# New byte offsets for the four hidden-operand buffers (hidA_hi, hidA_lo, hidB_hi, hidB_lo) in the shared SBUF slab of the trunk kernel

A Trainium2 kernel in raw Bass, reviewed for correctness before it was run.

## The reference

~~~python
import numpy as np
import jax
import jax.numpy as jnp
from jax import lax
D_MODEL = 2048
BATCH = 1
SEQ = 256
DEPTH = 2
CHUNK = 64
RET_WIDTH = D_MODEL // 2
RET_HEADS = 4
RET_HEAD_DIM = RET_WIDTH // RET_HEADS
ROPE_BASE = 10000.0
RET_GN_EPS = 1e-5
RWKV_WIDTH = D_MODEL - RET_WIDTH
RWKV_HEAD_DIM = 64
RWKV_HEADS = RWKV_WIDTH // RWKV_HEAD_DIM
RWKV_LN_EPS = 64e-5
def _rwkv_lora_rank(mult, power):
    return max(32, int(round(mult * RWKV_WIDTH ** power / 32)) * 32)
DECAY_RANK = _rwkv_lora_rank(1.8, 0.5)
ICLR_RANK = _rwkv_lora_rank(1.8, 0.5)
VRES_RANK = _rwkv_lora_rank(1.3, 0.5)
GATE_RANK = _rwkv_lora_rank(0.6, 0.8)
RET_IN = 4 * RET_WIDTH
RWKV_IN = 3 * RWKV_WIDTH + DECAY_RANK + ICLR_RANK + GATE_RANK
EVEN_IN = RET_IN + RWKV_IN
LRU_WIDTH = D_MODEL
LRU_BLOCK = 256
LRU_BLOCKS = LRU_WIDTH // LRU_BLOCK
CONV_WIDTH = 4
LRU_C = 8.0
D_FF = 4 * D_MODEL
NORM_EPS = 1e-6
N_EVEN = (DEPTH + 1) // 2
N_ODD = DEPTH // 2
kernel_name = 'hybrid_retention_rwkv7_rglru_trunk'
def _rmsnorm(x, g):
    x32 = x.astype(jnp.float32)
    y = x32 * lax.rsqrt(jnp.mean(x32 * x32, axis=-1, keepdims=True) + NORM_EPS)
    return (y * g.astype(jnp.float32)).astype(x.dtype)
def _head_norm(y, eps):
    mu = jnp.mean(y, axis=-1, keepdims=True)
    var = jnp.mean(jnp.square(y - mu), axis=-1, keepdims=True)
    return (y - mu) * lax.rsqrt(var + eps)
def _split(z, sizes):
    return jnp.split(z, np.cumsum(sizes)[:-1].tolist(), axis=-1)
def _time_shift(z):
    return jnp.pad(z, ((0, 0), (1, 0), (0, 0)))[:, :-1]
def _rotary(t):
    T, d = t.shape[1], t.shape[-1]
    inv = 1.0 / (ROPE_BASE ** (jnp.arange(0, d, 2, dtype=jnp.float32) / d))
    ang = jnp.arange(T, dtype=jnp.float32)[:, None] * inv[None, :]
    cos = jnp.cos(ang)[None, :, None, :]
    sin = jnp.sin(ang)[None, :, None, :]
    t1, t2 = jnp.split(t, 2, axis=-1)
    return jnp.concatenate([t1 * cos - t2 * sin, t2 * cos + t1 * sin], axis=-1)
def _to_chunks(t):
    B, T, H, d = t.shape
    return t.reshape(B, T // CHUNK, CHUNK, H, d).transpose(1, 0, 3, 2, 4)
def _from_chunks(t):
    Nc, B, H, C, d = t.shape
    return t.transpose(1, 0, 3, 2, 4).reshape(B, Nc * C, H, d)
def _retention(q, k, v):
    B, _, H, dk = q.shape
    dv = v.shape[-1]
    log_g = jnp.log1p(-jnp.exp2(-5.0 - jnp.arange(H, dtype=jnp.float32)))
    pos = jnp.arange(CHUNK, dtype=jnp.float32)
    intra_decay = jnp.exp(log_g[:, None, None] * jnp.abs(pos[:, None] - pos[None, :]))
    q_decay = jnp.exp(log_g[:, None] * (pos + 1.0))[:, :, None]
    k_decay = jnp.exp(log_g[:, None] * (CHUNK - 1.0 - pos))[:, :, None]
    chunk_decay = jnp.exp(log_g * CHUNK)[:, None, None]
    def step(state, qkv):
        qc, kc, vc = qkv
        scores = jnp.einsum('bhnd,bhmd->bhnm', qc, kc) * intra_decay
        out = (jnp.einsum('bhnm,bhme->bhne', scores, vc)
               + jnp.einsum('bhnd,bhde->bhne', qc * q_decay, state))
        state = state * chunk_decay + jnp.einsum('bhmd,bhme->bhde', kc * k_decay, vc)
        return state, out
    s0 = jnp.zeros((B, H, dk, dv), jnp.float32)
    _, out = lax.scan(step, s0, (_to_chunks(q), _to_chunks(k), _to_chunks(v)))
    return _from_chunks(out)
def _rwkv7_scan(r, w, k, v, kk, a):
    B, T, H, N = r.shape
    def step(S, inp):
        r_t, w_t, k_t, v_t, kk_t, a_t = inp
        sa = jnp.einsum('bhvk,bhk->bhv', S, kk_t)
        S = (S * w_t[:, :, None, :]
             - jnp.einsum('bhv,bhk->bhvk', sa, kk_t * a_t)
             + jnp.einsum('bhv,bhk->bhvk', v_t, k_t))
        return S, jnp.einsum('bhvk,bhk->bhv', S, r_t)
    tm = lambda t: jnp.moveaxis(t, 1, 0)
    s0 = jnp.zeros((B, H, N, N), jnp.float32)
    _, y = lax.scan(step, s0, (tm(r), tm(w), tm(k), tm(v), tm(kk), tm(a)))
    return jnp.moveaxis(y, 0, 1)
def _even_mixer(h, w_in, w_out, mu, w0, w2, a0, a2, g2, k_k, k_a, r_k, lnx_w, lnx_b,
                v_first, v_res):
    B, T, _ = h.shape
    heads = lambda t, n: t.reshape(B, T, n, -1)
    z = (h @ w_in).astype(jnp.float32)
    z_ret, z_rw = z[..., :RET_IN], z[..., RET_IN:]
    q, k, v, g = _split(z_ret, [RET_WIDTH] * 4)
    q = _rotary(heads(q, RET_HEADS))
    k = _rotary(heads(k, RET_HEADS)) * (RET_HEAD_DIM ** -0.5)
    y_ret = _head_norm(_retention(q, k, heads(v, RET_HEADS)), RET_GN_EPS)
    out_ret = jax.nn.silu(g) * y_ret.reshape(B, T, RET_WIDTH)
    zs = z_rw + mu * (_time_shift(z_rw) - z_rw)
    r, kr, vr, wl, al, gl = _split(zs, [RWKV_WIDTH] * 3 + [DECAY_RANK, ICLR_RANK, GATE_RANK])
    decay = jnp.exp(-jnp.exp(-jax.nn.softplus(-(w0 + jnp.tanh(wl) @ w2)) - 0.5))
    iclr = jax.nn.sigmoid(a0 + al @ a2)
    gate = jax.nn.sigmoid(gl) @ g2
    if v_res is None:
        v_first = vr
    else:
        v0, v1, v2 = v_res
        vr = vr + (v_first - vr) * jax.nn.sigmoid(v0 + (vr @ v1) @ v2)
    kk = heads(kr * k_k, RWKV_HEADS)
    kk = kk / jnp.maximum(jnp.linalg.norm(kk, axis=-1, keepdims=True), 1e-12)
    kr = kr * (1.0 + (iclr - 1.0) * k_a)
    rh, kh, vh, wh, ah = [heads(t, RWKV_HEADS) for t in (r, kr, vr, decay, iclr)]
    y_rw = _rwkv7_scan(rh, wh, kh, vh, kk, ah)
    y_rw = _head_norm(y_rw, RWKV_LN_EPS).reshape(B, T, RWKV_WIDTH) * lnx_w + lnx_b
    bonus = (jnp.sum(rh * kh * r_k, axis=-1, keepdims=True) * vh).reshape(B, T, RWKV_WIDTH)
    out_rw = (y_rw + bonus) * gate
    mixed = jnp.concatenate([out_ret, out_rw], axis=-1).astype(h.dtype) @ w_out
    return mixed, v_first
def _linear_combine(left, right):
    a_l, b_l = left
    a_r, b_r = right
    return a_l * a_r, a_r * b_l + b_r
def _odd_mixer(h, w_in, conv_w, conv_b, gx_w, gx_b, ga_w, ga_b, lam, w_out):
    B, T, _ = h.shape
    z = (h @ w_in).astype(jnp.float32)
    y_br, x_br = jnp.split(z, 2, axis=-1)
    y_br = jax.nn.gelu(y_br, approximate=True)
    x_br = lax.conv_general_dilated(
        x_br, conv_w.astype(jnp.float32)[:, None, :], window_strides=(1,),
        padding=[(CONV_WIDTH - 1, 0)], dimension_numbers=('NWC', 'WIO', 'NWC'),
        feature_group_count=LRU_WIDTH) + conv_b
    xb = x_br.reshape(B, T, LRU_BLOCKS, LRU_BLOCK)
    gate_x = jax.nn.sigmoid(jnp.einsum('btni,nij->btnj', xb, gx_w).reshape(B, T, LRU_WIDTH) + gx_b)
    gate_a = jax.nn.sigmoid(jnp.einsum('btni,nij->btnj', xb, ga_w).reshape(B, T, LRU_WIDTH) + ga_b)
    log_a = -LRU_C * gate_a * jax.nn.softplus(-lam)
    a = jnp.exp(log_a)
    b = x_br * gate_x * jnp.sqrt(-jnp.expm1(2.0 * log_a))
    _, hs = lax.associative_scan(_linear_combine, (a, b), axis=1)
    return (y_br * hs).astype(h.dtype) @ w_out
def _sq_relu_mlp(h, w1, w2):
    return jnp.square(jax.nn.relu(h @ w1)) @ w2
def setup_inputs(seed: int = 0) -> dict:
    key = jax.random.key(seed)
    ks = iter(jax.random.split(key, 48))
    f32 = jnp.float32
    def normal(shape, scale):
        return jax.random.normal(next(ks), shape, f32) * scale
    def uniform(shape, lo, hi):
        return jax.random.uniform(next(ks), shape, f32, lo, hi)
    def gain(shape):
        return 1.0 + normal(shape, 0.02)
    NE1 = N_EVEN - 1
    ramp = jnp.linspace(0.0, 1.0, RWKV_WIDTH, dtype=f32)
    s = uniform((N_ODD, LRU_WIDTH), 0.9, 0.999) ** (1.0 / LRU_C)
    return {
        'x': normal((BATCH, SEQ, D_MODEL), 1.0),
        'ev_norm': gain((N_EVEN, D_MODEL)),
        'ev_w_in': normal((N_EVEN, D_MODEL, EVEN_IN), D_MODEL ** -0.5),
        'ev_w_out': normal((N_EVEN, RET_WIDTH + RWKV_WIDTH, D_MODEL), (RET_WIDTH + RWKV_WIDTH) ** -0.5),
        'rw_mu': uniform((N_EVEN, RWKV_IN), 0.2, 0.8),
        'rw_w0': -6.5 + 5.0 * ramp ** 0.85 + normal((N_EVEN, RWKV_WIDTH), 0.1),
        'rw_w2': normal((N_EVEN, DECAY_RANK, RWKV_WIDTH), 0.5 * DECAY_RANK ** -0.5),
        'rw_a0': normal((N_EVEN, RWKV_WIDTH), 0.1),
        'rw_a2': normal((N_EVEN, ICLR_RANK, RWKV_WIDTH), 0.5 * ICLR_RANK ** -0.5),
        'rw_g2': normal((N_EVEN, GATE_RANK, RWKV_WIDTH), GATE_RANK ** -0.5),
        'rw_k_k': 0.85 + normal((N_EVEN, RWKV_WIDTH), 0.02),
        'rw_k_a': 1.0 + normal((N_EVEN, RWKV_WIDTH), 0.02),
        'rw_r_k': -0.04 + normal((N_EVEN, RWKV_HEADS, RWKV_HEAD_DIM), 0.1),
        'rw_lnx_w': gain((N_EVEN, RWKV_WIDTH)),
        'rw_lnx_b': normal((N_EVEN, RWKV_WIDTH), 0.02),
        'rw_v0': 1.0 + normal((NE1, RWKV_WIDTH), 0.1),
        'rw_v1': normal((NE1, RWKV_WIDTH, VRES_RANK), RWKV_WIDTH ** -0.5),
        'rw_v2': normal((NE1, VRES_RANK, RWKV_WIDTH), 0.5 * VRES_RANK ** -0.5),
        'od_norm': gain((N_ODD, D_MODEL)),
        'od_w_in': normal((N_ODD, D_MODEL, 2 * LRU_WIDTH), D_MODEL ** -0.5),
        'od_conv_w': normal((N_ODD, CONV_WIDTH, LRU_WIDTH), CONV_WIDTH ** -0.5),
        'od_conv_b': normal((N_ODD, LRU_WIDTH), 0.02),
        'od_gx_w': normal((N_ODD, LRU_BLOCKS, LRU_BLOCK, LRU_BLOCK), LRU_BLOCK ** -0.5),
        'od_gx_b': normal((N_ODD, LRU_WIDTH), 0.02),
        'od_ga_w': normal((N_ODD, LRU_BLOCKS, LRU_BLOCK, LRU_BLOCK), LRU_BLOCK ** -0.5),
        'od_ga_b': normal((N_ODD, LRU_WIDTH), 0.02),
        'od_lam': jnp.log(s) - jnp.log1p(-s),
        'od_w_out': normal((N_ODD, LRU_WIDTH, D_MODEL), LRU_WIDTH ** -0.5),
        'ff_norm': gain((DEPTH, D_MODEL)),
        'ff_w1': normal((DEPTH, D_MODEL, D_FF), D_MODEL ** -0.5),
        'ff_w2': normal((DEPTH, D_FF, D_MODEL), D_FF ** -0.5),
        'final_norm': gain((D_MODEL,)),
    }
def reference(x, ev_norm, ev_w_in, ev_w_out, rw_mu, rw_w0, rw_w2, rw_a0, rw_a2, rw_g2,
              rw_k_k, rw_k_a, rw_r_k, rw_lnx_w, rw_lnx_b, rw_v0, rw_v1, rw_v2,
              od_norm, od_w_in, od_conv_w, od_conv_b, od_gx_w, od_gx_b, od_ga_w, od_ga_b,
              od_lam, od_w_out, ff_norm, ff_w1, ff_w2, final_norm):
    h = x
    v_first = None
    for layer in range(DEPTH):
        if layer % 2 == 0:
            e = layer // 2
            v_res = None if e == 0 else (rw_v0[e - 1], rw_v1[e - 1], rw_v2[e - 1])
            mix, v_first = _even_mixer(
                _rmsnorm(h, ev_norm[e]), ev_w_in[e], ev_w_out[e], rw_mu[e], rw_w0[e], rw_w2[e],
                rw_a0[e], rw_a2[e], rw_g2[e], rw_k_k[e], rw_k_a[e], rw_r_k[e],
                rw_lnx_w[e], rw_lnx_b[e], v_first, v_res)
        else:
            o = layer // 2
            mix = _odd_mixer(
                _rmsnorm(h, od_norm[o]), od_w_in[o], od_conv_w[o], od_conv_b[o],
                od_gx_w[o], od_gx_b[o], od_ga_w[o], od_ga_b[o], od_lam[o], od_w_out[o])
        h = h + mix
        h = h + _sq_relu_mlp(_rmsnorm(h, ff_norm[layer]), ff_w1[layer], ff_w2[layer])
    return _rmsnorm(h, final_norm)
_drawn_inputs = setup_inputs
def setup_inputs(seed=0):
    import zlib
    import numpy as np
    out = dict(_drawn_inputs(seed))
    spreads = {}
    factors = {'rw_w2': 4.131,
     'rw_a0': 3.375,
     'rw_k_k': 94.583,
     'rw_k_a': 6.277,
     'rw_lnx_w': 7.459,
     'rw_lnx_b': 5.472,
     'od_norm': 12.846,
     'od_gx_b': 25.037,
     'od_ga_b': 27.104,
     'final_norm': 23.826,
     'od_conv_b': 3.489,
     'ff_norm': 4.307}
    for name, (base, spread) in spreads.items():
        noise = np.random.default_rng([zlib.crc32(name.encode()), seed]).standard_normal(out[name].shape)
        drawn = base * np.exp(spread * noise) if base else spread * noise
        out[name] = jnp.asarray(drawn.astype(out[name].dtype))
    for name, factor in factors.items():
        out[name] = (out[name] * factor).astype(out[name].dtype)
    return out
~~~

## The kernel before

This version passed the check below.

Parts that the change does not touch are left out, as marked.

~~~python
from contextlib import ExitStack
import concourse.bass as bass
from concourse import mybir
ALU = mybir.AluOpType
ACT = mybir.ActivationFunctionType
AX_X = mybir.AxisListType.X
F32 = mybir.dt.float32
F32R = mybir.dt.float32r
P = 128
T = 256
HALVES = T // P
D = 2048
KT = D // P
WIDE = 512
UNITS = 8
KU = KT // UNITS
RING = 4
CHUNK = 64
NCHUNK = T // CHUNK
RET_W = 1024
RET_HEADS = 4
RW_BLOCKS = 8
LEVELS = 6
CONV = 4
SLAB = 212832
LORA_W = 288
FF = 8192
QUARTERS = FF // D
NORM_EPS = 1e-6
RET_EPS = 1e-5
RW_EPS = 64e-5
DECAY_C = 0.6065306597126334
LRU_C = 8.0
LRU_BLOCKS = 8
COLS = {}
for _name, _n in (("mu", 27), ("w0", 8), ("a0", 8), ("k_k", 8), ("k_a", 8), ("r_k", 8), ("lnx_w", 8), ("lnx_b", 8),
                  ("ev_norm", 16), ("ff_norm0", 16), ("od_norm", 16), ("ff_norm1", 16), ("conv_w", 64),
                  ("conv_b", 16), ("gx_b", 16), ("ga_b", 16), ("lam", 16)):
    COLS[_name] = (sum(n for _, n in COLS.values()), _n)
NPAR = sum(n for _, n in COLS.values())
CIDENT, CONES, CLEVEL, CSTRICT, CINCL, CSEG = 0, 128, 256, 256 + 128 * LEVELS, 384 + 128 * LEVELS, 448 + 128 * LEVELS
NCONST = CSEG + 256
def trunk(nc, x_in, params, consts, cossin, rdecay, ev_w_in, ev_w_out, rw_w2, rw_a2, rw_g2, od_w_in, gx_w, ga_w,
          od_w_out, ff_w1, ff_w2, final_norm, out):
    ctx = ExitStack()
    with ctx:
        def sb(name, shape, dt=F32, scope=ctx):
            return scope.enter_context(nc.sbuf_tensor(name, shape, dt))
        sems = {}
        def sem(name):
            if name not in sems:
                sems[name] = ctx.enter_context(nc.semaphore(name))
            return sems[name]
        def nbytes(shape):
            n = 4
            for v in shape[1:]:
                n *= v
            return -(-n // 32) * 32
        slab_start = -(-nc.sbuf_base // 32) * 32
        slab = sb("slab", [P, SLAB // 4])
        class Region:
            def __init__(self, at):
                self.at = at
            def __call__(self, name, shape, dt=F32):
                t = nc.alloc_sbuf_tensor_at(name, shape, dt, offset=slab_start + self.at)
                self.at += nbytes(shape)
                assert self.at <= SLAB, (name, self.at)
                return t
        lasting = Region(0)
        x = lasting("x", [P, HALVES, D])
        xT_hi = lasting("xT_hi", [P, KT, T], F32R)
        xT_lo = lasting("xT_lo", [P, KT, T], F32R)
        raw = lasting("raw", [P, RING, KU, WIDE])
        w_hi = lasting("w_hi", [P, RING, KU, WIDE], F32R)
        w_lo = lasting("w_lo", [P, RING, KU, WIDE], F32R)
        HALF = KT // 2 * T * 4
        low, shared_end = lasting.at, lasting.at + 93568
        lasting = Region(shared_end)
        par = lasting("par", [P, NPAR])
        con = lasting("con", [P, NCONST])
        ssq = lasting("ssq", [P, 4, HALVES])
        rstd = lasting("rstd", [P, HALVES])
        lam = lasting("lam", [P, 6, KT])
        stg = lasting("stg", [P, 2, HALVES, WIDE])
        junk = lasting("junk", [P, WIDE])
        ident = con[:, CIDENT:CIDENT + P]
        at_a = Region(low)
        hidA_hi, hidA_lo = (at_a(n, [P, KT // 2, T], F32R) for n in ("hidA_hi", "hidA_lo"))
        at_b = Region(low + 4 * HALF)
        hidB_hi, hidB_lo = (at_b(n, [P, KT // 2, T], F32R) for n in ("hidB_hi", "hidB_lo"))
        early = Region(low)
        ret_tok = early("ret_tok", [P, 8, HALVES, WIDE])
        z = early("z", [P, 3 * RW_BLOCKS, T])
        rw = Region(early.at)
        lora_in = rw("lora_in", [P, 4, T])
        lora_w = rw("lora_w", [P, 3, P])
        half_bias = rw("half_bias", [P, 2, RW_BLOCKS])
        rw_matrices = rw.at
        def diagonal(name):
            return rw(name, [P, NCHUNK, P])
        v_bd, beta_bd, key_bd, kappa_bd = (diagonal(n) for n in ("v_bd", "beta_bd", "key_bd", "kappa_bd"))
        v_tok, key_tok, beta_tok = (diagonal(n) for n in ("v_tok", "key_tok", "beta_tok"))
        level_a, inv_t, seen_v = (diagonal(n) for n in ("level_a", "inv_t", "seen_v"))
        seen_y = rw("seen_y", [P, 2, NCHUNK, CHUNK])
        state = rw("state", [P, 2, P])
        scaled, rhs_u, u_bd = (rw(n, [P, P]) for n in ("scaled", "rhs_u", "u_bd"))
        decay = rw("decay", [P, NCHUNK, CHUNK + 1])
        decay_end = rw("decay_end", [P, NCHUNK])
        extra = rw("extra", [P, 4, T])
        rt = Region(rw_matrices)
        qT, kT = rt("qT", [P, 8, T]), rt("kT", [P, 8, T])
        table_d = rt("table_d", [P, RET_HEADS, HALVES, T])
        scores = rt("scores", [P, 2, HALVES, T])
        rstat, rmean, rdev = (rw("rstat", [P, HALVES, 6]), rw("rmean", [P, RET_HEADS, HALVES, 2]),
                              rw("rdev", [P, RET_HEADS, HALVES]))
        od_a = Region(low)
        gate_a = od_a("gate_a", [P, KT, T])
        od_b = Region(low + 4 * HALF)
        gate_x = od_b("gate_x", [P, KT, T])
        x_rest = Region(low + 2 * HALF)
        conv = x_rest("conv", [P, KT, T])
        x_raw = od_b("x_raw", [P, KT, T + CONV - 1])
        gate_w = od_b("gate_w", [P, 2, 2, 2, T])
        gate_t = od_b("gate_t", [P, KT, T])
        acc = [ctx.enter_context(nc.psum_tensor(f"acc{i}", [P, WIDE], F32)) for i in range(4)]
        tp = [ctx.enter_context(nc.psum_tensor(f"tp{i}", [P, WIDE], F32)) for i in range(4)]
        def pcol(name, k):
            return par[:, COLS[name][0] + k:COLS[name][0] + k + 1]
        def xT(kt):
            return xT_hi[:, kt, :], xT_lo[:, kt, :]
        def hid(kt):
            a, b = (hidA_hi, hidA_lo) if kt < KT // 2 else (hidB_hi, hidB_lo)
            return a[:, kt % (KT // 2), :], b[:, kt % (KT // 2), :]
        raw_landed = [sem(f"raw_landed{i}") for i in range(RING)]
        hi_ready, lo_ready, unit_used = sem("hi_ready"), sem("lo_ready"), sem("unit_used")
        t_done = [sem("t_done0"), sem("t_done1")]
        x_landed = [sem(f"x_landed{k}") for k in range(4)]
        x_updated, ssq_done = sem("x_updated"), sem("ssq_done")
        stg_written, squared, t_hi, lhs_ready, z_ready = (sem("stg_written"), sem("squared"), sem("t_hi"),
                                                         sem("lhs_ready"), sem("z_ready"))
        var_ready, std_ready, rstd_ready = sem("var_ready"), sem("std_ready"), sem("rstd_ready")
        def wait_count(eng, s, value):
            if not isinstance(value, int) or value > 0:
                eng.wait_ge(s, value)
        def load_unit(sp, n, j, w, row0, col0, wide=WIDE):
            wait_count(sp, lo_ready, 8 * n + j - RING + 1)
            src = w[bass.ds(row0 + j * KU * P, KU * P), bass.ds(col0, wide)].rearrange("(k p) n -> p k n", p=P)
            sp.dma_start(raw[:, j % RING, :, 0:wide], src).then_inc(raw_landed[j % RING], 16)
        def split_hi(act, n, j, wide=WIDE):
            act.wait_ge(raw_landed[j % RING], 16 * (2 * n + j // RING + 1))
            wait_count(act, unit_used, 8 * n + j - RING + 1)
            act.activation(w_hi[:, j % RING, :, 0:wide], raw[:, j % RING, :, 0:wide], ACT.Copy).then_inc(hi_ready, 1)
        def split_lo(dve, n, j, wide=WIDE):
            dve.wait_ge(hi_ready, 8 * n + j + 1)
            dve.tensor_tensor(w_lo[:, j % RING, :, 0:wide], raw[:, j % RING, :, 0:wide],
                              w_hi[:, j % RING, :, 0:wide], ALU.subtract).then_inc(lo_ready, 1)
        def multiply_part(pe, n, part, lhs, bank, wide=WIDE):
            j, kt, h = part // 4, part // 2, part % 2
            if part % 4 == 0:
                pe.wait_ge(lo_ready, 8 * n + j + 1)
            hi, lo = lhs(kt)
            o, tok = acc[2 * bank + h][:, 0:wide], slice(h * P, (h + 1) * P)
            wh, wl = w_hi[:, j % RING, kt % KU, 0:wide], w_lo[:, j % RING, kt % KU, 0:wide]
            nc.tensor.matmul(o, hi[:, tok], wh, start=(kt == 0), stop=False)
            nc.tensor.matmul(o, hi[:, tok], wl, start=False, stop=False)
            last = nc.tensor.matmul(o, lo[:, tok], wh, start=False, stop=(kt == KT - 1))
            if part % 4 == 3:
                last.then_inc(unit_used, 1)
        def multiply_unit(pe, n, j, lhs, bank, wide=WIDE):
            for part in range(4 * j, 4 * j + 4):
                multiply_part(pe, n, part, lhs, bank, wide)
        def sp_group(sp, g, w, row0, col0, side=None):
            for j in range(UNITS):
                row = row0 + (D // 2 if j < UNITS // 2 else -(D // 2)) if g.get("swap") else row0
                load_unit(sp, g["n"], j, w, row, col0, g["wide"])
                if side:
                    side("sp", sp, j)
        def pe_group(pe, g, lhs, prev=None, side=None):
            if g["free"]:
                pe.wait_ge(*g["free"])
            for j in range(UNITS):
                if j == 2 and prev:
                    pe_post(pe, prev)
                if callable(g["need"]):
                    g["need"](pe, j)
                elif g["need"] is not None and j in (0, 6):
                    pe.wait_ge(lhs_ready, g["need"][j // 6])
                multiply_unit(pe, g["n"], j, lhs, g["bank"], g["wide"])
                if side:
                    side("pe", pe, j)
        def act_group(act, g, prev=None, side=None):
            for j in range(UNITS):
                split_hi(act, g["n"], j, g["wide"])
                if j == 2 and prev:
                    act_evacuate(act, prev)
                if j == 5 and prev:
                    act_after_transpose(act, prev)
                if side:
                    side("act", act, j)
        def dve_group(dve, g, prev=None, side=None):
            for j in range(UNITS):
                split_lo(dve, g["n"], j, g["wide"])
                if j == 2 and prev:
                    dve_evacuate(dve, prev)
                if j == 5 and prev:
                    dve_after_transpose(dve, prev)
                if j == 7 and prev:
                    dve_finish_norm(dve, prev)
                if side:
                    side("dve", dve, j)
        def act_evacuate(act, g):
            if g["post"] in ("square", "z"):
                act.wait_ge(unit_used, 8 * (g["n"] + 1))
                act.wait_ge(rstd_ready, g["norm"])
                wait_count(act, t_done[g["bank"]], g["tused"])
                for h in range(HALVES):
                    last = act.activation(stg[:, g["bank"], h, 0:g["wide"]], acc[2 * g["bank"] + h][:, 0:g["wide"]],
                                          g.get("func", ACT.Relu if g["post"] == "square" else ACT.Copy),
                                          scale=rstd[:, h:h + 1])
                    last.then_inc(stg_written, 1)
        def pool_square(pool, g):
            pool.wait_ge(stg_written, 2 * g["stg"] + 2)
            s = stg[:, g["bank"], :, :]
            pool.tensor_tensor(s, s, s, ALU.mult).then_inc(squared, 1)
        def pe_post(pe, g):
            b = g["bank"]
            if g["post"] == "x":
                if not g["transposed"]:
                    return
                if g.get("loaded"):
                    pe.wait_ge(x_landed[g["col"] // WIDE], 16)
                else:
                    pe.wait_ge(x_updated, g["xu"] + 1)
                src = lambda h, c: x[:, h, g["col"] + c * P:g["col"] + (c + 1) * P]
            else:
                if g["post"] == "square":
                    pe.wait_ge(squared, g["hid"] + 1)
                else:
                    pe.wait_ge(stg_written, 2 * g["stg"] + 2)
                src = lambda h, c: stg[:, b, h, c * P:min((c + 1) * P, g["wide"])]
            if g["tp"]:
                pe.wait_ge(*g["tp"])
            for c in range(-(-g["wide"] // P)):
                for h in range(HALVES):
                    s = src(h, c)
                    last = nc.tensor.transpose(tp[2 * b + c // 2][0:s.shape[1], (c % 2) * T + h * P:(c % 2) * T + (h + 1) * P],
                                               s, ident)
            last.then_inc(t_done[b], 1)
        def act_squares(act, g, col):
            for h in range(HALVES):
                if g.get("loaded"):
                    act.wait_ge(x_landed[col // WIDE], 16)
                else:
                    act.wait_ge(x_updated, g["xu"] + 1)
                wait_count(act, ssq_done, HALVES * g["xs"] + h)
                act.activation(junk[:, :], x[:, h, col:col + WIDE], ACT.Square,
                               accum_out=ssq[:, col // WIDE, h:h + 1]).then_inc(ssq_done, 1)
        def act_deviation_of_x(act, g):
            act.wait_ge(var_ready, 2 * g["norm"])
            act.activation(rstd[:, :], rstd[:, :], ACT.Sqrt).then_inc(std_ready, 1)
        def dve_variance_of_x(dve, g):
            dve.wait_ge(ssq_done, HALVES * (g["xs"] + 1))
            dve.tensor_reduce(rstd[:, :], ssq[:, :, :].rearrange("p g h -> p h g"), AX_X, ALU.add).then_inc(var_ready, 1)
            dve.wait_ge(var_ready, 2 * g["norm"] - 1)
            dve.tensor_scalar(rstd[:, :], rstd[:, :], 1.0 / D, NORM_EPS, ALU.mult, ALU.add).then_inc(var_ready, 1)
        def act_after_transpose(act, g):
            b = g["bank"]
            if g["post"] == "x" and g.get("summed", True):
                if not g.get("loaded"):
                    act_squares(act, g, g["col"])
                if g["transposed"]:
                    act.wait_ge(t_done[b], g["tused"] + 1)
                    for c in range(4):
                        kt = g["col"] // P + c
                        act.activation(xT_hi[:, kt, :], tp[2 * b + c // 2][:, (c % 2) * T:(c % 2 + 1) * T], ACT.Copy,
                                       scale=pcol(g["gain"], kt)).then_inc(t_hi, 1)
                if g["col"] == 3 * WIDE and not g.get("loaded"):
                    act_deviation_of_x(act, g)
            if g["post"] == "square":
                act.wait_ge(t_done[b], g["tused"] + 1)
                for c in range(2):
                    t = (hidA_hi if g["g"] < 2 else hidB_hi)[:, (4 * g["g"] + 2 * c) % 8:(4 * g["g"] + 2 * c) % 8 + 2, :]
                    act.activation(t, tp[2 * b + c][:, :].rearrange("p (c t) -> p c t", c=2), ACT.Copy).then_inc(t_hi, 1)
        def dve_evacuate(dve, g):
            if g["post"] == "x" and not g.get("loaded"):
                dve.wait_ge(unit_used, 8 * (g["n"] + 1))
                for h in range(HALVES):
                    xs = x[:, h, g["col"]:g["col"] + WIDE]
                    last = dve.tensor_tensor(xs, acc[2 * g["bank"] + h][:, :], xs, ALU.add)
                last.then_inc(x_updated, 1)
        def dve_after_transpose(dve, g):
# ... lines 292 to 302 left out
            if g["post"] == "square":
                for c in range(2):
                    k = (4 * g["g"] + 2 * c) % 8
                    a, l = (hidA_hi, hidA_lo) if g["g"] < 2 else (hidB_hi, hidB_lo)
                    dve.wait_ge(t_hi, g["thi"] + c + 1)
                    dve.tensor_tensor(l[:, k:k + 2, :], tp[2 * b + c][:, :].rearrange("p (c t) -> p c t", c=2),
# ... lines 309 to 394 left out
        LORA = dict(n=0, bank=0, post="z", wide=LORA_W, free=None, need=(12, 16), tused=2, stg=0, norm=1,
# ... lines 396 to 403 left out
        RET_IN = 4 * RET_W
        RET_N, RET_STG = 7, 7
# ... lines 406 to 416 left out
        HEADS = ((slice(0, 64), slice(0, 64)), (slice(64, 128), slice(64, 128)))
        R_BLOCK, K_BLOCK, V_BLOCK = 0, RW_BLOCKS, 2 * RW_BLOCKS
# ... lines 419 to 581 left out
        def act_result_hi(act, n):
            act.wait_ge(sem("gated"), n + 1)
            act.activation(hidB_hi[:, bass.ds(n, 1), :].rearrange("p o t -> p (o t)"), cen_t, ACT.Copy).then_inc(sem("rw_hi"), 1)
        def dve_result_lo(dve, n):
            dve.wait_ge(sem("rw_hi"), n + 1)
            dve.tensor_tensor(hidB_lo[:, bass.ds(n, 1), :].rearrange("p o t -> p (o t)"), cen_t,
                              hidB_hi[:, bass.ds(n, 1), :].rearrange("p o t -> p (o t)"), ALU.subtract)\
               .then_inc(sem("rw_split"), 1)
            dve.wait_ge(sem("rw_split"), n + 1)
# ... lines 591 to 903 left out
        def rwkv(role, eng, parts):
            LAST = RW_BLOCKS - 1
# ... lines 906 to 969 left out
        RET_DONE = 2 * (RET_STG + 8)
        LAST = RW_BLOCKS - 1
        QK_BANKS = ((2, 3), (0, 1), (2, 3), (0, 1))
        OUT_BANKS = (tp[2], tp[3], tp[0], tp[1])
        SCORE_BANKS = (acc[3], acc[2], acc[3], acc[2])
        Y_BANKS = (acc[2], acc[3], tp[2], tp[3])
        def y_ret(h, half=None):
            return qT[:, 2 * h:2 * h + 2, :] if half is None else qT[:, 2 * h + half, :]
        def retention(role, eng, g, w):
# ... lines 979 to 990 left out
            elif role == "dve":
# ... lines 992 to 1040 left out
                for h in range(RET_HEADS):
                    once(eng, "ret_hi", h + 1)
                    eng.tensor_tensor(hidA_lo[:, 2 * h:2 * h + 2, :], Y_BANKS[h][:, :].rearrange("p (c t) -> p c t", c=2),
                                      hidA_hi[:, 2 * h:2 * h + 2, :], ALU.subtract).then_inc(sem("ret_split"), 1)
                split_lo(eng, n, 7)
            elif role == "act":
# ... lines 1047 to 1070 left out
                for h in range(RET_HEADS):
                    once(eng, "y_turned", h + 1)
                    eng.activation(hidA_hi[:, 2 * h:2 * h + 2, :], Y_BANKS[h][:, :].rearrange("p (c t) -> p c t", c=2),
                                   ACT.Copy).then_inc(sem("ret_hi"), 1)
                split_hi(eng, n, 7)
# ... lines 1076 to 1144 left out
        C_EVEN_OUT = dict(n=15, tused=(6, 5), xu=0, xs=4, thi=16, lhs=16, norm=1)
        def mixed(kt):
            return hid((kt + KT // 2) % KT)
        def even_out_group(k):
            return dict(residual(C_EVEN_OUT, k, "ff_norm0"), swap=True, need=None,
# ... lines 1150 to 1168 left out
        C_ODD = after_mlp(C_MLP0, "od_norm")
        ODD_STG, ODD_Z = C_ODD["stg"], 14
# ... lines 1171 to 1189 left out
        def prepare_lambda(role, eng):
            src = par[:, COLS["lam"][0]:COLS["lam"][0] + KT]
            a, e, zz, z2, q, out8 = (lam[:, i, :] for i in range(6))
            if role == "dve":
# ... lines 1194 to 1213 left out
        def odd_conv(dve, n, taps):
            for i in taps:
                j = CONV - 1 - i
                for b in (2 * n, 2 * n + 1):
                    view, tap = x_raw[:, b, j:j + T], par[:, COLS["conv_w"][0] + KT * j + b:COLS["conv_w"][0] + KT * j + b + 1]
                    if i == 0:
                        ins = dve.tensor_scalar(conv[:, b, :], view, tap, pcol("conv_b", b), ALU.mult, ALU.add)
# ... lines 1221 to 1253 left out
        def odd_product(role, eng, k):
            a, c = ((hidA_hi, hidA_lo) if k < 2 else (hidB_hi, hidB_lo)), 4 * (k % 2)
            if role == "pool":
                once(eng, "scanned", k + 1)
# ... lines 1258 to 1343 left out
        C_ODD_OUT = dict(C_ODD, n=C_ODD["n"] + 8, tused=[t + 4 for t in C_ODD["tused"]])
# ... lines 1345 to 1347 left out
        C_END = after_mlp(C_MLP1, None)
# ... lines 1349 to 1457 left out
def kernel(**inputs):
# ... lines 1459 to 1479 left out
    args = {k: nc.dram_tensor(f"in_{k}", v.shape, mybir.dt.from_np(v.dtype), kind="ExternalInput").ap()
            for k, v in arrays.items()}
    out = nc.dram_tensor("out", (T, D), F32, kind="ExternalOutput").ap()
# ... lines 1483 to 1486 left out
~~~

## The change

The four split fp32r operand buffers used to sit back to back in two pairs inside the shared part of the slab. Each now gets its own `Region`, with a small skew: 1024 bytes before `hidA_lo`, 256 before `hidB_hi`, and a further 64 before `hidB_lo`. The high and low halves of an operand then no longer start at matching power-of-two offsets. Shapes, dtypes and the instruction streams stay as they were.

~~~diff
--- before.py
+++ after.py
@@ -83,12 +83,12 @@
         lam = lasting("lam", [P, 6, KT])
         stg = lasting("stg", [P, 2, HALVES, WIDE])
         junk = lasting("junk", [P, WIDE])
         ident = con[:, CIDENT:CIDENT + P]
-        at_a = Region(low)
-        hidA_hi, hidA_lo = (at_a(n, [P, KT // 2, T], F32R) for n in ("hidA_hi", "hidA_lo"))
-        at_b = Region(low + 4 * HALF)
-        hidB_hi, hidB_lo = (at_b(n, [P, KT // 2, T], F32R) for n in ("hidB_hi", "hidB_lo"))
+        hidA_hi = Region(low)("hidA_hi", [P, KT // 2, T], F32R)
+        hidA_lo = Region(low + HALF + 1024)("hidA_lo", [P, KT // 2, T], F32R)
+        hidB_hi = Region(low + 4 * HALF + 256)("hidB_hi", [P, KT // 2, T], F32R)
+        hidB_lo = Region(low + 5 * HALF + 256 + 64)("hidB_lo", [P, KT // 2, T], F32R)
         early = Region(low)
         ret_tok = early("ret_tok", [P, 8, HALVES, WIDE])
         z = early("z", [P, 3 * RW_BLOCKS, T])
         rw = Region(early.at)
~~~

## The check

The check is the build for the chip, then a run in the instruction-level simulator with its race detector on. The run must end, and the outputs must be finite and agree with the reference within bounds. The ways it can end:

A. it passes
B. a data race: two accesses to the same memory (SBUF, PSUM or DRAM) that nothing orders, a PSUM bank conflict among them
C. a semaphore race: a wait that different increments can meet, or an increment or clear that is not ordered with a wait and can change what the wait sees
D. deadlock or hang: instructions wait on each other for ever, whether the build finds the cycle, the simulator stops, or the run times out
E. NaN or inf turns up in an output or on the way
F. wrong values: finite, but they differ from the reference by more than the check allows
G. a read of memory that was never written or still holds another tile's data, or an access out of bounds
H. the build refuses the kernel: no space, an operand or instruction that the hardware rules do not allow, or a check of the builder such as low-precision accumulation
I. the chip stops the program with an error

## The review, before the run

**Offsets.** `HALF` = 8·256·4 = 8192 bytes. The ranges below are bytes per partition, counted from `low`.

| Buffer | Before | After |
|---|---|---|
| `hidA_hi` | 0–8192 | 0–8192 |
| `hidA_lo` | 8192–16384 | 9216–17408 |
| `hidB_hi` | 32768–40960 | 33024–41216 |
| `hidB_lo` | 40960–49152 | 41280–49472 |

The four do not overlap each other. All stay below 93568, where `par` begins. Every start is a multiple of 32, so fp32r alignment holds. The `SLAB` assert passes: `low` = 98304, `shared_end` = 191872, and the last buffer ends at 209568. `alloc_sbuf_tensor_at` already allowed overlapping tenants, so a build refusal is unlikely.

**Semaphore counts.** No wait or increment changes, so no new deadlock or semaphore race can come from counting. PSUM banks are untouched.

**Other tenants.** The old offsets were matched to what else lives in this space.
- `ret_tok` covers 0–32768.
- `z` covers 32768–57344, in 1024-byte blocks: r in blocks 0–7, k in 8–15, v in 16–23.
- In the odd layer, `gate_a` covers 0–16384, `conv` 16384–32768, `gate_x` 32768–49152, and `x_raw` 49152–65728.

**RWKV results over `z` (least trusted).** `act_result_hi` writes `hidB_hi[:, bass.ds(n, 1), :]` and `dve_result_lo` writes `hidB_lo[:, bass.ds(n, 1), :]`, once per block.
- Before, hi block n was exactly r block n, and lo block n was exactly k block n. Both belong to the head pair just finished.
- Now hi block n runs from 33024 + 1024n. Its last 256 bytes are columns 0–63 of r block n+1.
- Lo block n runs from 41280 + 1024n. Its last 320 bytes are columns 0–79 of k block n+1.
- For n = 0..6 those columns belong to a block whose recurrence is still to come. The visible working buffers (`key_bd`, `kappa_bd`, `extra`) are single.
- If trip n+1 also rewrites r or k in place, it damages the tail of result n as well.

**What orders the two.** ACT waits on `gated`. DVE waits on `rw_hi` and then on its own `rw_split`. So DVE's later reads are ordered. Pool, ACT and PE entering trip n+1 had no need to wait for `rw_split` of block n before touching z block n+1, because the bytes were disjoint. ACT in particular leaves `act_result_hi` while DVE is still writing the low half. An early read of k block n+1 by another engine is therefore probably unordered against that write. The body of `rwkv` is not shown, so this is likely and not proved. If every reader happens to sit behind DVE's wait, those reads are ordered.

**Further overlaps.**
- `hidA_lo` block 7 covers the first 1024 bytes of `ret_tok` group 4, which is v of head 0, half 0. It is written after `ret_hi` reaches 4. That follows PE's last turn, so PE's earlier reads precede it; this looks safe.
- The same block covers `conv` block 0. The product of quarter 1 writes it, probably after quarter 0 has used it.
- `hidB_lo` block 7 reaches 320 bytes into `x_raw` block 0, including its three padding columns. Any early clear of that padding during the first MLP is now unordered with hidden writes and PE reads.
- `hidB_lo` blocks 0–3 reach into `gate_x` block 12, which may still be needed by the last quarter of `odd_product`.

**Numerics and uninitialised reads.** The stray bytes are written and finite, so NaN is unlikely. Replacing k by a rounding residue for 80 of 256 tokens would exceed any sensible bound. Passing would need r and k of block n+1 consumed before result n is written.

The overlap looks certain; what remains open is whether the detector reports an unordered pair. With several engines crossing trips independently and several other shifted overlaps, an unordered pair is slightly more likely.

A 4%, B 52%, C 1%, D 1%, E 2%, F 37%, G 2%, H 1%, I 0%.

Forecast: B

## The result

The version failed with a data race.

~~~text
RaceCondition: Single-core race (core 0)
WRITE(hidB_lo_65) without proper synchronization with prior op READ(gate_x_97) which is DVE instruction #1221, but this WRITE is only synchronized with DVE instructions through #1220.
Prior Instruction I-7117 : DVE TensorScalarPtr wait:S[restarts_set]>=4 out=[dt.float32@gate_t_101_set+3072:[[4096, 128], [1, 1024]]] in=[dt.float32@conv_98_set+3072:[[4096, 128], [1, 1024]], 0, dt.float32@gate_x_97_set+3072:[[4096, 128], [1, 1024]]] op0=AluOpType.mult reverse0=False op1=AluOpType.add reverse1=False apply_transpose=False is_tensor_scalar_addr=False is_scalar_tensor_tensor=True is_tensor_tensor_scan=True negate_second_output=False  update:S[scanned]++1
Current Instruction I-7131 : DVE TensorTensor wait:S[odd_hi]>=3 out=[dt.float32r@hidB_lo_65_set:[[2048, 128], [1, 1024]]] in=[dt.float32@gate_t_101_set+2048:[[4096, 128], [1, 1024]], dt.float32r@hidB_hi_64_set:[[2048, 128], [1, 1024]]] op=AluOpType.subtract  update:S[odd_split]++1
~~~

## The repair

A later version passed the same check. Against the failing version:

~~~diff
--- before.py
+++ after.py
@@ -65,35 +65,38 @@
                 t = nc.alloc_sbuf_tensor_at(name, shape, dt, offset=slab_start + self.at)
                 self.at += nbytes(shape)
                 assert self.at <= SLAB, (name, self.at)
                 return t
         lasting = Region(0)
         x = lasting("x", [P, HALVES, D])
         xT_hi = lasting("xT_hi", [P, KT, T], F32R)
         xT_lo = lasting("xT_lo", [P, KT, T], F32R)
         raw = lasting("raw", [P, RING, KU, WIDE])
+        lasting.at += 64
         w_hi = lasting("w_hi", [P, RING, KU, WIDE], F32R)
+        lasting.at += 192
         w_lo = lasting("w_lo", [P, RING, KU, WIDE], F32R)
         HALF = KT // 2 * T * 4
-        low, shared_end = lasting.at, lasting.at + 93568
+        low = -(-lasting.at // 2048) * 2048
+        shared_end = low + 93568
         lasting = Region(shared_end)
         par = lasting("par", [P, NPAR])
         con = lasting("con", [P, NCONST])
         ssq = lasting("ssq", [P, 4, HALVES])
         rstd = lasting("rstd", [P, HALVES])
         lam = lasting("lam", [P, 6, KT])
         stg = lasting("stg", [P, 2, HALVES, WIDE])
         junk = lasting("junk", [P, WIDE])
         ident = con[:, CIDENT:CIDENT + P]
-        hidA_hi = Region(low)("hidA_hi", [P, KT // 2, T], F32R)
-        hidA_lo = Region(low + HALF + 1024)("hidA_lo", [P, KT // 2, T], F32R)
-        hidB_hi = Region(low + 4 * HALF + 256)("hidB_hi", [P, KT // 2, T], F32R)
-        hidB_lo = Region(low + 5 * HALF + 256 + 64)("hidB_lo", [P, KT // 2, T], F32R)
+        at_a = Region(low)
+        hidA_hi, hidA_lo = (at_a(n, [P, KT // 2, T], F32R) for n in ("hidA_hi", "hidA_lo"))
+        at_b = Region(low + 4 * HALF)
+        hidB_hi, hidB_lo = (at_b(n, [P, KT // 2, T], F32R) for n in ("hidB_hi", "hidB_lo"))
         early = Region(low)
         ret_tok = early("ret_tok", [P, 8, HALVES, WIDE])
         z = early("z", [P, 3 * RW_BLOCKS, T])
         rw = Region(early.at)
         lora_in = rw("lora_in", [P, 4, T])
         lora_w = rw("lora_w", [P, 3, P])
         half_bias = rw("half_bias", [P, 2, RW_BLOCKS])
         rw_matrices = rw.at
         def diagonal(name):
~~~

## Which parts matter

Each of these was run through the same check:

- only the part of the repair at lines 74 to 77 (from `w_hi = lasting("w_hi", [P, RING, KU, WIDE], F32R)`) of the failing version: failed with a data race, as before
- only the part of the repair at lines 87 to 90 (from `hidA_hi = Region(low)("hidA_hi", [P, KT // 2, T], F32R)`) of the failing version: passed the check

## Why

The fault is `hidB_lo` under its new offset, `Region(low + 5 * HALF + 256 + 64)`. It conflicts with `gate_x`, which starts at `low + 4 * HALF`. `HALF` is 8192, and the byte offsets below count from `low`, per partition.

**The overlap.** `gate_x` starts at 32768, and each block is 1024 bytes. The prior instruction reads `gate_x_97_set+3072`, 1024 elements, which is blocks 12 to 15, bytes 45056 to 49152. The current instruction writes `hidB_lo_65_set`, 1024 elements from its start, which is blocks 0 to 3.

- Before the change `hidB_lo` began at 40960, so these blocks ended at 45056, exactly where that read begins.
- After the change it begins at 41280, so they end at 45376.
- The shared bytes are 45056 to 45376. These 320 bytes are the first 80 columns of `gate_x` block 12.

**The order.** Quarters of four blocks are counted from 0.

- The write is the low half of quarter 2: it takes `gate_t` at +2048 and waits for `odd_hi>=3`.
- The read belongs to the scan of quarter 3: its offsets are +3072, it waits for `restarts_set>=4`, and it increments `scanned`.
- In `odd_product`, Pool waits by `once(eng, "scanned", k + 1)`. For k = 2 that is 3, so it covers the scans of quarters 0 to 2 only.
- The steps from Pool to `odd_hi` are left out above, but the message agrees: the write is ordered with DVE through #1220, and the quarter-3 scan is #1221.
- Both instructions run on DVE and the scan comes first in program order. The detector still wants a semaphore wait between them, and none covers the scan.

**Why the old layout held.** `hidB_lo` blocks 0 to 3 lay exactly on `gate_x` blocks 8 to 11, which are quarter 2. The third increment of `scanned` releases just those bytes. Blocks 4 to 7 lay exactly on quarter 3, which the fourth increment releases. The skew shifted the buffer against these release units while the waits stayed the same.

**The repair.** The part at lines 87 to 90 puts the four buffers in two back-to-back pairs, from `low` and from `low + 4 * HALF`. Alone it passed. It cures the fault rather than silencing the check, because the write no longer touches bytes of quarter 3.

The part at lines 74 to 77 adds 64 bytes before `w_hi` and 192 before `w_lo` and rounds `low` up to 2048. Alone it failed with a data race. By arithmetic `low` goes from 98304 to 100352, and every buffer placed relative to `low` moves with it, so the 320-byte overlap stays. This part has nothing to do with the fault.

**Not settled.** The skewed `hidB_hi` and `hidB_lo` also reach into r and k of the next `z` block in the RWKV part. The reported race is in the odd layer, and no value comparison is shown. Whether the `z` overlap spoils values is therefore open. Since only the whole group of four offsets was tried, no run shows whether the 1024 or 256 skew alone would fail. By the ranges, any positive shift of `hidB_lo` within a quarter would reach quarter 3 (not run).

## On a chip

For the reported pair, harm looks unlikely: both instructions go through the one in-order DVE queue, and the scan should read those 80 columns at its start while the subtract writes them at its end. This is inferred from the access patterns. The Trainium skill's VectorE page reports stale same-engine read-after-write without a semaphore but measures no write-after-read, and whether the other shifted overlaps would corrupt values on a chip is not shown.

## The review in hindsight

The letter and the general cause were right. The deciding step was to set the new ranges against the other tenants instead of only against each other: "The old offsets were matched to what else lives in this space." The exact buffers are in the review: "`hidB_lo` blocks 0–3 reach into `gate_x` block 12, which may still be needed by the last quarter of `odd_product`."

That entry was left last and hedged, while the RWKV overlap over `z` was named as the least trusted place. The report came from the odd layer. The count that would have raised it was within reach: with `c` set to `4 * (k % 2)`, blocks 0 to 3 of `hidB_lo` belong to k = 2. The shown Pool wait `once(eng, "scanned", k + 1)` then covers only three scans, while block 12 belongs to the fourth quarter. That the reader is the scan itself, on DVE, stands in lines left out above.

The RWKV passage looks for a race between DVE and another engine; DVE's wait there on its own `rw_split` comes after the write, so it orders DVE's later reads but not its earlier ones. The reported pair is on DVE alone, where program order did not satisfy the detector.

## What to carry to other kernels

When buffers share bytes with others over time, an offset can be part of the synchronisation: each wait releases a certain byte range, and the new tenant must stay inside it. After any skew or padding, compute the range of each single write against the ranges of every older tenant's last reads and writes, and check that the wait's count covers them. Moving the whole region by a common amount keeps these relations, while moving one tenant alone can break them. Do not take program order on an engine such as DVE as enough: the race detector here refused a write after a read on DVE where no wait covered the read.
